# A change to a kernel

A Trainium2 kernel in Tile. Each change is traced through the code before it is run; then its result is given, and at the end why.

## The inputs

From the reference program:

~~~python
D_MODEL = 2048
BATCH = 1
SEQ = 256
DEPTH = 1
CHUNK = 64
Q_BLOCK = 128
N_MEM = 256
D_MIX = D_MODEL
FOX_HEADS = 8
FOX_HEAD_DIM = 128
FOX_WIDTH = FOX_HEADS * FOX_HEAD_DIM
HGRN_HEADS = 8
HGRN_KEY_DIM = 128
HGRN_VAL_DIM = (D_MIX - FOX_WIDTH) // HGRN_HEADS
HGRN_KEY_WIDTH = HGRN_HEADS * HGRN_KEY_DIM
HGRN_VAL_WIDTH = HGRN_HEADS * HGRN_VAL_DIM
IN_SPLIT_SIZES = (FOX_WIDTH, FOX_WIDTH, FOX_WIDTH, FOX_HEADS,
                  HGRN_KEY_WIDTH, HGRN_KEY_WIDTH, HGRN_VAL_WIDTH, HGRN_VAL_WIDTH)
N_IN = sum(IN_SPLIT_SIZES)
IN_SPLIT_POINTS = tuple(int(v) for v in np.cumsum(IN_SPLIT_SIZES)[:-1])
XATTN_HEADS = 4
XATTN_HEAD_DIM = D_MODEL // XATTN_HEADS
D_FF = ((8 * D_MODEL // 3 + 255) // 256) * 256
CONV_WIDTH = 3
LN_EPS = 1e-5
RMS_EPS = 1e-6
MASK_VALUE = -1e30
MIN_FORGET = 1e-6
DEEPNORM_ALPHA = (2 * DEPTH) ** 0.25
DEEPNORM_BETA = (8 * DEPTH) ** -0.25
kernel_name = 'hymba_fox_hgrn2_deepnorm_convffn_encoder'
_first_inputs = setup_inputs
~~~

The reference program's inputs, by name, type and shape:

~~~text
x: float32 [1, 256, 2048]
mem: float32 [1, 256, 2048]
w_in: float32 [1, 2048, 7176]
fox_f_bias: float32 [1, 8]
hgrn_lb_logits: float32 [1, 1024]
hgrn_norm_w: float32 [1, 1024]
w_out: float32 [1, 2048, 2048]
ln1_g: float32 [1, 2048]
ln1_b: float32 [1, 2048]
xq_w: float32 [1, 2048, 2048]
xk_w: float32 [1, 2048, 2048]
xv_w: float32 [1, 2048, 2048]
xo_w: float32 [1, 2048, 2048]
ln2_g: float32 [1, 2048]
ln2_b: float32 [1, 2048]
ffn_up: float32 [1, 2048, 11264]
conv_w: float32 [1, 3, 11264]
conv_b: float32 [1, 11264]
ffn_down: float32 [1, 5632, 2048]
ln3_g: float32 [1, 2048]
ln3_b: float32 [1, 2048]
~~~

## The kernel

This version passes the check below. Parts that the changes do not touch are left out, as marked.

~~~python
import math
from contextlib import ExitStack
import numpy as np
import concourse.bass as bass
import concourse.tile as tile
from concourse import mybir
from concourse._compat import with_exitstack
F32 = mybir.dt.float32
F32R = mybir.dt.float32r
I32 = mybir.dt.int32
U8 = mybir.dt.uint8
AF = mybir.ActivationFunctionType
ALU = mybir.AluOpType
AX = mybir.AxisListType
PSUM = bass.MemoryType.PSUM
DRAM = bass.MemoryType.DRAM
P = 128
D = 2048
S = 256
KD = D // P
DFF = 5632
NF = DFF // P
ALPHA = 2.0 ** 0.25
LN_EPS = 1e-5
RMS_EPS = 1e-6
MASK_VALUE = -1e30
MIN_FORGET = 1e-6
QSCALE = 128.0 ** -0.5
XSCALE = 512.0 ** -0.5
LEVELS = (8, 16, 32, 64)
RAW_BUFS = 3
UNITS = 38
HALVES = 2
PAIRS = NF // 2 // HALVES
SEVEN = ((5, 5), (6, 6))
SUMS_FROM = 76
AFFINE_ON_DVE = ((0, 1, 0), (0, 1, 1), (1, 0, 1))
LOWER_ON_POOL = ((0, 1, 1), (0, 2, 0), (0, 2, 1), (0, 3, 0), (0, 3, 1))
@with_exitstack
def tile_encoder_layer(ctx: ExitStack, tc: tile.TileContext, aps, out):
    nc = tc.nc
    wp = ctx.enter_context(tc.tile_pool(name="wp", bufs=1))
    up = ctx.enter_context(tc.tile_pool(name="up", bufs=1))
    cp = ctx.enter_context(tc.tile_pool(name="cp", bufs=1))
    tp = ctx.enter_context(tc.tile_pool(name="tp", bufs=1))
    ps = ctx.enter_context(tc.tile_pool(name="ps", bufs=1, space=PSUM))
    dp = ctx.enter_context(tc.tile_pool(name="dp", bufs=1, space=DRAM))
    def unit(shape, dtype=F32, name="u"):
        return up.tile(shape, dtype, name=name, tag="u", bufs=UNITS)
    def bank(name, tag):
        return ps.tile([P, 512], F32, name=name, tag=tag, bufs=4)
    def tmp(shape, name, bufs=2, dtype=F32):
        return tp.tile(shape, dtype, name=name, tag=name, bufs=bufs)
    def r3(ap, a):
        return ap.rearrange("p (a b) -> p a b", a=a)
    def flat(ap):
        return ap.rearrange("p a b -> p (a b)")
    def hold(inst, after):
        tc.add_manual_dep(inst.ins, after.ins.name, mybir.DependencyInfo(
            mybir.DependencyClass.NoSync, mybir.DependencyReason.DATA), reason="hold")
    def split(hi, lo, src, engine=nc.vector):
        nc.scalar.copy(hi, src)
        engine.tensor_tensor(lo, src, hi.bitcast(F32), op=ALU.subtract)
    def k_of(act, k):
        return act[k // 2][:, k % 2]
    program = []
    state = {"dma": 0, "split": 0, "ahead": 1, "slot": 0}
    loads = []
    class Load:
        def __init__(self, src, into=None, cols=2048):
            self.src, self.into, self.cols = src, into, cols
        def dma(self, pieces=1):
            self.raw = wp.tile([P, 2048], F32, name="raw", tag="raw", bufs=RAW_BUFS)
            n = self.cols // pieces
            for i in range(pieces):
                cols = slice(i * n, (i + 1) * n)
                state["load"] = nc.sync.dma_start(self.raw[:, cols], self.src[:, cols])
        def split(self):
            if self.into is not None:
                split_act(self.into, r3(self.raw, 8), 0, 8)
                return
            self.halves = []
            if self.cols % 1024:
                w = unit([P, 2, 512], F32R, name="wone")
                split(w[:, 0], w[:, 1], self.raw[:, 0:512])
                self.halves.append((w[:, 0], w[:, 1]))
            for c in range(self.cols % 1024, self.cols, 1024):
                hi = unit([P, 1024], F32R, name="whi")
                lo = unit([P, 1024], F32R, name="wlo")
                split(hi, lo, self.raw[:, c:c + 1024])
                self.halves.append((hi, lo))
    class LaterLoad(Load):
        def dma(self, pieces=1):
            self.src = self.src()
            super().dma(pieces)
    def fetch(dst, src):
        hold(nc.sync.dma_start(dst, src), state["load"])
    def split_act(act, raw, k0, k1):
        for k in range(k0, k1, 2):
            t = unit([P, 2, 2, S], F32R, name="act")
            split(t[:, :, 0], t[:, :, 1], raw[:, k - k0:k - k0 + 2])
            act.append(t)
    def slot(srcs, body, post=None, ahead=None):
        mine = [x if isinstance(x, Load) else Load(x) for x in srcs]
        loads.extend(mine)
        program.append(("slot", mine, len(loads), body, post, ahead))
    def then(fn):
        program.append(("do", fn))
    def background(make):
        program.append(("bg", make))
    def finish():
        program.append(("finish",))
    def set_ahead(n):
        program.append(("do", lambda: state.update(ahead=n)))
    pending, deferred = [], {}
    def later(fn, slots=1):
        deferred.setdefault(state["slot"] + slots, []).append(fn)
    def pump():
        while pending:
            try:
                next(pending[0])
                return
            except StopIteration:
                pending.pop(0)
    def advance(dma_to, split_to):
        while True:
            while state["dma"] < min(dma_to, state["split"] + RAW_BUFS, len(loads)):
                loads[state["dma"]].dma(2 if state["dma"] == 2 else 1)
                state["dma"] += 1
            if state["split"] >= min(split_to, len(loads)):
                return
            loads[state["split"]].split()
            state["split"] += 1
    def run():
        for entry in program:
            kind = entry[0]
            if kind == "do":
                entry[1]()
            elif kind == "bg":
                pending.append(entry[1]())
            elif kind == "finish":
                while pending:
                    pump()
                while deferred:
                    state["slot"] += 1
                    for fn in deferred.pop(state["slot"], []):
                        fn()
            else:
                _, mine, end, body, post, ahead = entry
                ahead = state["ahead"] if ahead is None else ahead
                advance(end + max(RAW_BUFS, ahead), end + ahead)
                if not body:
                    continue
                state["slot"] += 1
                pump()
                for fn in deferred.pop(state["slot"], []):
                    fn()
                make_sums(mine[0].halves[0][0][:, 0:1].bitcast(F32))
                body(*[m.halves for m in mine])
                if post:
                    post()
    def ft_steps(acc, halves, act, k0=0, k1=KD):
        def operands(k):
            hi, lo = halves[k // 8]
            cols = slice((k % 8) * P, (k % 8) * P + P)
            return hi[:, cols], lo[:, cols], k_of(act, k)
        for kk in range(k0, k1, KD):
            group = [(k, *operands(k)) for k in range(kk, min(kk + KD, k1))]
            for k, hi, _, x in group:
                nc.tensor.matmul(acc, lhsT=hi, rhs=flat(x), start=k == 0, stop=False)
            for k, _, lo, x in group:
                nc.tensor.matmul(acc[:, 0:S], lhsT=lo, rhs=x[:, 0], start=False, stop=k == KD - 1)
    def block_steps(acc, halves, act, k0, k1, t):
        ts = slice(t * P, t * P + P)
        for k in range(k0, k1):
# ... lines 176 to 186 left out
    def evac_ft(acc, dst):
        half = tmp([P, S], "half")
        nc.scalar.copy(half, acc[:, S:2 * S])
        nc.vector.tensor_tensor(dst, acc[:, 0:S], half, op=ALU.add)
    def product_ft(src, act, evac):
        cell = []
        def body(halves):
            cell.append(bank("acc", "g"))
            ft_steps(cell[0], halves, act)
        slot([src], body, lambda: evac(cell[0]))
    def products(srcs, act, evacs, steps=None):
        acc = []
        def body(*halves):
            acc.extend(bank("acc", "g") for _ in halves)
            for t in range(2 if steps else 1):
                for c in range(4):
                    for i, h in enumerate(halves):
                        if steps:
                            steps(t, c, i)
                            block_steps(acc[i], h, act, 4 * c, 4 * c + 4, t)
                        else:
                            ft_steps(acc[i], h, act, 4 * c, 4 * c + 4)
        def post():
            for a, evac in zip(acc, evacs):
                evac(a)
        slot(srcs, body, post, ahead=0 if steps else None)
    def tok_steps(acc, halves, act, ku, t, first, last):
        for j in range(4):
            hi, lo = halves[j // 2]
            cols = slice((j % 2) * 512, (j % 2) * 512 + 512)
            x = k_of(act, ku * 4 + j)
            ts = slice(t * P, t * P + P)
            nc.tensor.matmul(acc[t], lhsT=x[:, 0, ts], rhs=hi[:, cols], start=first and j == 0, stop=False)
            nc.tensor.matmul(acc[t], lhsT=x[:, 0, ts], rhs=lo[:, cols], start=False, stop=False)
            nc.tensor.matmul(acc[t], lhsT=x[:, 1, ts], rhs=hi[:, cols], start=False, stop=last and j == 3)
    def product_tok(srcs, act, evac, order=None, stagger=0, between=None, inside=None):
        order = order or list(range(len(srcs)))
        n = len(order)
        acc = []
        def body(i):
            def run_body(halves):
                if i == 0:
                    acc.extend(bank("acc", "g") for _ in range(2))
                for t in range(2):
                    tok_steps(acc, halves, act, order[i], t, i == 0, i == n - 1)
            return run_body
        def post():
            for t in range(2):
                evac(t, acc[t])
        def last_ones(*halves):
            for t in range(2):
                for i, h in enumerate(halves, n - stagger):
                    tok_steps(acc, h, act, order[i], t, False, i == n - 1)
                    if t == 1 and inside:
                        inside(n - 1 - i)
                evac(t, acc[t])
        for i in range(n - stagger):
            slot([srcs[order[i]]], body(i), post if i == n - 1 else None)
            if between:
                between(i)
        if stagger:
            slot([srcs[order[i]] for i in range(n - stagger, n)], last_ones, ahead=3 if inside else None)
    sums_to_make, made = [], {}
    def weight_sums(keys, src):
        def ops(key):
            w = src(key)
            t = dp.tile([P, 2048], F32, name=f"wsum{len(made)}")
            made[key] = t
            pool = nc.gpsimd
            yield lambda: pool.dma_start(r3(t[:, 0:1024], 2), w[:, 0:512].unsqueeze(1).broadcast_to((P, 2, 512)))
            yield lambda: pool.dma_start(t[:, 0:1024], w[:, 512:1536], accum_op=ALU.add)
            yield lambda: pool.dma_start(t[:, 1024:1536], t[:, 512:1024])
            yield lambda: pool.dma_start(t[:, 1024:1536], w[:, 512:1024], accum_op=ALU.add)
            yield lambda: pool.dma_start(t[:, 1536:2048], t[:, 1024:1536])
            yield lambda: pool.dma_start(t[:, 1536:2048], w[:, 1536:2048], accum_op=ALU.add)
        for i in range(0, len(keys), 4):
            for step in zip(*[list(ops(k)) for k in keys[i:i + 4]]):
                sums_to_make.extend(step)
    def make_sums(seen):
        if sums_to_make and state["slot"] >= SUMS_FROM:
            i = len(sums_to_make) % 8
            nc.vector.tensor_copy(marks[:, i:i + 1], seen)
            seen = nc.gpsimd.tensor_copy(marks[:, 8 + i:9 + i], marks[:, i:i + 1])
            hold(sums_to_make.pop(0)(), seen)
    def three(acc, x, w, start, stop):
        nc.tensor.matmul(acc, lhsT=x[0], rhs=w[0], start=start, stop=False)
        nc.tensor.matmul(acc, lhsT=x[0], rhs=w[1], start=False, stop=False)
        nc.tensor.matmul(acc, lhsT=x[1], rhs=w[0], start=False, stop=stop)
    def x_of(pair, t, kk):
        ts = slice(t * P, t * P + P)
        return pair[:, kk, 0, ts], pair[:, kk, 1, ts]
    def block_of(pair, i):
        cols = slice(i * 512, i * 512 + 512)
        return pair[0][:, cols], pair[1][:, cols]
    def columns_1024(pieces, sums, act, act_sums, seven, evac_early, evac, stagger):
        rest = [i for i in range(len(pieces)) if i not in seven]
        order, free = [], len(rest) - stagger
        for n, i in enumerate(seven):
            order += [i] + rest[n * free // len(seven):(n + 1) * free // len(seven)]
        order += rest[free:]
        one, two = {}, {}
        def into(d, key, tag):
            start = key not in d
            if start:
                d[key] = bank("acc", tag)
            return d[key], start
        def seven_body(i):
            def body(ws, ts):
                w11, (w22, w21) = ws[0], (block_of(ws[1], 0), block_of(ws[1], 1))
                (t1, t3), (t2, t4) = ([block_of(t, j) for j in range(2)] for t in ts)
                x, s = act[i], [(act_sums[i][:, 0, j], act_sums[i][:, 1, j]) for j in range(4)]
                stop = i == seven[-1]
                for key, a, b in ((1, x_of(x, 0, 0), w11), (5, s[0], t1), (6, s[1], t2), (7, s[2], t3)):
                    acc, start = into(one, key, "m")
                    three(acc, a, b, start, stop)
                for key, a, b in ((2, x_of(x, 0, 1), w21), (3, s[3], w22), (4, x_of(x, 1, 1), t4)):
                    acc, start = into(two, key, "g")
                    three(acc, a, b, start, False)
            return body
        def eight(ws, i, t, h, stop):
            acc, start = into(two, ((2, 3), (4, 8))[t][h], "g")
            for kk in range(2):
                three(acc, x_of(act[i], t, kk), block_of(ws[kk], 1 - h), start and kk == 0, stop and kk == 1)
        def eight_body(i):
            def body(ws):
                for t in range(2):
                    for h in range(2):
                        eight(ws, i, t, h, False)
            return body
        def last_body(*wss):
            ends = order[-stagger:]
            for t in range(2):
                for h in range(2):
                    for i, ws in zip(ends, wss):
                        eight(ws, i, t, h, i == ends[-1])
                    evac(t, h, two[((2, 3), (4, 8))[t][h]])
        for i in order[:-stagger]:
            if i in seven:
                slot([Load(pieces[i][:, 512:2048], cols=1536), LaterLoad(sums[i])], seven_body(i),
                     (lambda: evac_early(one)) if i == seven[-1] else None)
            else:
                slot([pieces[i]], eight_body(i))
        slot([pieces[i] for i in order[-stagger:]], last_body)
    ident = cp.tile([P, P], F32, name="ident")
    masks = cp.tile([P, 5, P], U8, name="masks")
    fbias = cp.tile([8, 1], F32, name="fbias")
    lb = cp.tile([P, 8], F32, name="lb")
    oml = cp.tile([P, 8], F32, name="oml")
    neg = cp.tile([P, 1], F32, name="neg")
    marks = cp.tile([P, 16], F32, name="marks")
    res = cp.tile([P, 2, D], F32, name="res")
    convp = cp.tile([P, 4, 2 * NF], F32, name="convp")
    hbuf = [cp.tile([P, S + 2], F32, name=f"hbuf{i}") for i in range(4)]
    ct = cp.tile([P, 2, 8], F32, name="ct")
    gbT = cp.tile([P, 2, KD], F32, name="gbT")
    stats = [cp.tile([P, 4, 6], F32, name=f"stats{t}") for t in range(2)]
    xT = []
    idle = cp.tile([P, P], mybir.dt.bfloat16, name="idle")
    nc.gpsimd.memset(idle, 0.0)
    def keep_warm(n):
        b = bank("warm", "m")
        for i in range(n):
            nc.tensor.matmul(b, lhsT=idle, rhs=idle.unsqueeze(1).broadcast_to((P, 4, P)), start=True, stop=True)
    def start():
        keep_warm(10)
        for w in loads[0:2]:
            w.raw = wp.tile([P, 2048], F32, name="raw", tag="raw", bufs=RAW_BUFS)
            w.halves = [(unit([P, 1024], F32R, name="whi"), unit([P, 1024], F32R, name="wlo")) for _ in range(2)]
        xraw = [unit([P, 4, S], name="xraw") for _ in range(4)]
        state["dma"] = state["split"] = 2
        def x(k0, k1):
            nc.sync.dma_start(xraw[k0 // 4][:, k0 % 4:k0 % 4 + k1 - k0], aps["xT"][:, k0:k1])
        def w(i, q):
            cols = slice(q * 512, (q + 1) * 512)
            nc.sync.dma_start(loads[i].raw[:, cols], loads[i].src[:, cols])
        def w_split(i, q):
            hi, lo = loads[i].halves[q // 2]
            cols = slice(q % 2 * 512, q % 2 * 512 + 512)
            split(hi[:, cols], lo[:, cols], loads[i].raw[:, q * 512:(q + 1) * 512])
        for q in range(4):
            x(4 * q, 4 * q + 2)
            w(0, q)
            x(4 * q + 2, 4 * q + 4)
            w(1, q)
        advance(3, 0)
        for q in range(4):
            split_act(xT, xraw[q][:, 0:2], 4 * q, 4 * q + 2)
            w_split(0, q)
            split_act(xT, xraw[q][:, 2:4], 4 * q + 2, 4 * q + 4)
            w_split(1, q)
# ... lines 377 to 417 left out
    def hgrn_products(g, d):
        w, wx = aps["w_ws"], aps["w_xs"]
        def into(key, j):
            def evac(acc):
                if key not in d:
                    d[key] = unit([P, 4, S], name=key)
                evac_ft(acc, d[key][:, j])
            return evac
        def tok_into(key, fn):
            def evac(t, acc):
                if key not in d:
                    d[key] = unit([P, 2, 512], name=key)
                fn(d[key][:, t], acc)
            return evac
# ... lines 432 to 442 left out
    def hgrn(g, d):
        F, Q, V, G = d["hz"], d["hq"], d["hv"], d["hg"]
# ... lines 445 to 448 left out
        K = unit([P, 4, S], name="hk")
        Kf = flat(K)
        nc.scalar.activation(Kf, Ff, AF.Sigmoid, scale=-1.0)
# ... lines 452 to 497 left out
        AT = unit([P, 2, 512], name="AT")
        hold(nc.gpsimd.memset(AT, 0.0), ready)
        yield
        def level(kk, qq):
            a = [bank("lev", "m") for _ in range(2)]
            for b in range(2):
                for j in range(4):
                    nc.tensor.matmul(a[b][:, j * P:(j + 1) * P], lhsT=kk[:, j, b * P:(b + 1) * P],
                                     rhs=qq[:, j, b * P:(b + 1) * P], start=True, stop=True)
            return a
        def place(a, m):
            for b in range(2):
                nc.vector.copy_predicated(r3(AT[:, b], 4), masks[:, m:m + 1].broadcast_to((P, 4, P)), r3(a[b], 4))
        def upper(t, h):
            return t.rearrange("p (n i) -> p n i", i=2 * h)[:, :, h:2 * h]
# ... lines 513 to 563 left out
        AO = unit([P, 512], name="AO")
        nc.scalar.copy(AO, off)
        yield
        Y = unit([P, 2, 512], name="hy")
# ... lines 568 to 602 left out
    def forget_weights():
        raw = unit([P, KD, 8], name="ffraw")
        fetch(raw, aps["w_ff"])
        for h in range(2):
            w = unit([P, 8, P], F32R, name="ffw")
            hold(nc.gpsimd.memset(w.bitcast(F32), 0.0), state["load"])
            ff_halves.append((w, raw[:, 8 * h:8 * h + 8]))
    def forget_product():
        for w, raw in ff_halves:
            split(w[:, :, 0:8], w[:, :, 32:40], raw)
        ff_acc.append(bank("ffacc", "g"))
        for k in range(KD):
            nc.tensor.matmul(ff_acc[0], lhsT=ff_halves[k // 8][0][:, k % 8], rhs=flat(k_of(xT, k)),
                             start=k == 0, stop=k == KD - 1)
    def forget_bias():
        acc = ff_acc[0]
# ... lines 619 to 644 left out
        scratch = dp.tile([1, 8 * S], F32, name="cscr")
# ... lines 646 to 655 left out
        yield
    def fox_products(g, d, between=None):
        w, wx = aps["w_ws"], aps["w_xs"]
        def q_into(j):
            def evac(acc):
                if j == 0:
                    d["fq"] = unit([P, 4, S], name="fq")
                half = tmp([P, S], "half")
                nc.scalar.activation(half, acc[:, S:2 * S], AF.Copy, scale=QSCALE)
                nc.vector.scalar_tensor_tensor(d["fq"][:, j], in0=acc[:, 0:S], scalar=QSCALE, in1=half,
                                               op0=ALU.mult, op1=ALU.add)
            return evac
        def k_into(j):
            def evac(acc):
                if j == 0:
                    d["fk"] = unit([P, 4, S], name="fk")
                evac_ft(acc, d["fk"][:, j])
            return evac
        def v_into(t, acc):
            if t == 0:
                d["fv"] = unit([P, 2, 512], name="fv")
            nc.scalar.copy(d["fv"][:, t], acc)
# ... lines 678 to 682 left out
    def fox(g, d):
        Q, K, V = d["fq"], d["fk"], d["fv"]
# ... lines 685 to 748 left out
    def add_residual(acc, c, t):
        z = res[:, t, c * 512:(c + 1) * 512]
        nc.vector.scalar_tensor_tensor(z, in0=z, scalar=ALPHA, in1=acc, op0=ALU.mult, op1=ALU.add)
        nc.vector.bn_stats(stats[t][:, c], z)
    def norm_params(t):
        mv = tmp([P, 2], "mv")
        v = tmp([P, 1], "lnv")
        nc.vector.bn_aggr(mv, stats[t])
        nc.vector.tensor_scalar(v, mv[:, 1:2], LN_EPS, None, ALU.add)
        rstd, state["norm"] = rsqrt(v, [P, 1], "ln")
        return mv, rstd
    def normalise(n, c, t):
        z = res[:, t, c * 512:(c + 1) * 512]
        mv, rstd = n["params"][t]
        gb = n["gb"][c]
        hold(nc.vector.scalar_tensor_tensor(z, in0=z, scalar=mv[:, 0:1], in1=gb[:, 0:512],
                                            op0=ALU.subtract, op1=ALU.mult), state["norm"])
        nc.vector.scalar_tensor_tensor(z, in0=z, scalar=rstd, in1=gb[:, 512:1024],
                                       op0=ALU.mult, op1=ALU.add)
    def load_gb(n, ln):
        for cc in range(4):
            b = unit([P, 1024], name="gb")
            fetch(b, aps["ln"][ln, cc:cc + 1].broadcast_to((P, 1024)))
            n["gb"].append(b)
    def block_output(w, pieces, act, n, ln, after=None, order=None, stagger=3, inside=None, affine=True):
        n["gb"], n["params"] = [], [None, None]
        def evac(c):
            def fn(t, acc):
                add_residual(acc, c, t)
                if c == 3:
                    n["params"][t] = norm_params(t)
                    if after:
                        after(t)
            return fn
        for c in range(4):
            product_tok([w[pieces * c + i] for i in range(pieces)], act, evac(c), order,
                        stagger=stagger if c == 3 else 0, inside=inside if c == 3 else None)
            if c == 1 and affine:
                then(lambda: load_gb(n, ln))
    def norm_transposed(n, act):
# ... lines 789 to 791 left out
        for c in range(4):
            yield
            tr = [bank("ntr", "m") for _ in range(2)]
            for i in range(2):
                for kk in range(2):
                    k = 4 * c + 2 * i + kk
                    for t in range(2):
                        nc.tensor.transpose(tr[i][:, kk * S + t * P:kk * S + (t + 1) * P],
                                            res[:, t, k * P:(k + 1) * P], ident)
            if c < 3:
                for t in range(2):
                    normalise(n, c + 1, t)
            for i in range(2):
                a = unit([P, 2, 2, S], F32R, name="act")
                split(a[:, :, 0], a[:, :, 1], r3(tr[i], 2))
                act.append(a)
    def standardise(n, c, t):
        z = res[:, t, c * 512:(c + 1) * 512]
        mv, rstd = n["params"][t]
        nc.vector.tensor_scalar(z, z, mv[:, 0:1], rstd, ALU.subtract, ALU.mult)
    def block_transposed(act, c, t):
        tr = bank("ntr", "m")
        for kk in range(4):
            k = 4 * c + kk
            nc.tensor.transpose(tr[:, kk * P:(kk + 1) * P], res[:, t, k * P:(k + 1) * P], ident)
        def parts():
            y = unit([P, 4, P], name="xf")
            for kk in range(4):
                k = 4 * c + kk
                g, b, x = gbT[:, 0, k:k + 1], gbT[:, 1, k:k + 1], tr[:, kk * P:(kk + 1) * P]
                if (t, c, kk // 2) in AFFINE_ON_DVE:
                    nc.vector.tensor_scalar(y[:, kk], x, g, b, ALU.mult, ALU.add)
                else:
                    nc.scalar.activation(y[:, kk], x, AF.Identity, bias=b, scale=g)
            yield
            for i in range(2):
                if t == 0:
                    act.append(unit([P, 2, 2, S], F32R, name="act"))
                a = act[2 * c + i][:, :, :, t * P:(t + 1) * P]
                split(a[:, :, 0], a[:, :, 1], y[:, 2 * i:2 * i + 2], nc.gpsimd if (t, c, i) in LOWER_ON_POOL else nc.vector)
            yield
        return parts()
    def affine(ln):
        for c in range(4):
            b = unit([P, 1024], name="gb")
            fetch(b, aps["ln"][ln, c:c + 1].broadcast_to((P, 1024)))
            yield
            for i, op in enumerate((ALU.mult, ALU.add)):
                for t in range(2):
                    z = res[:, t, c * 512:(c + 1) * 512]
                    nc.vector.tensor_tensor(z, z, b[:, i * 512:(i + 1) * 512], op=op)
                yield
    memT, x1T, oT, x2T = [], [], [], []
    KT, QT, V, PT = {}, {}, {}, {}
    def feature_into(d, h, j):
        def evac(acc):
            if j == 0:
                d[h] = []
            if j % 2 == 0:
                d[h].append(unit([P, 2, 2, S], F32R, name="act"))
            y = tmp([P, S], "cy", bufs=5)
            evac_ft(acc, y)
            t = d[h][j // 2]
            later(lambda: split(t[:, j % 2, 0], t[:, j % 2, 1], y))
        return evac
    def value_into(h):
        def evac(t, acc):
            if t == 0:
                V[h] = [unit([P, 2, 512], F32R, name="xv") for _ in range(2)]
            split(V[h][0][:, t], V[h][1][:, t], acc)
        return evac
    PARTS = ((0, 0), (0, 1), (1, 0))
    def scores(h):
        yield
        s = bank("xs", "m")
        for b in range(2):
            for j in range(4):
                for i, (x, y) in enumerate(PARTS):
                    nc.tensor.matmul(s[:, b * S:(b + 1) * S], lhsT=QT[h][j // 2][:, j % 2, x, b * P:(b + 1) * P],
                                     rhs=KT[h][j // 2][:, j % 2, y], start=j == 0 and i == 0, stop=j == 3 and i == 2)
        mx = tmp([P, 2], "xmx")
        sm = tmp([P, 2], "xsm")
        pr = unit([P, 2, S], name="xp")
        nc.vector.tensor_reduce(mx, r3(s, 2), axis=AX.X, op=ALU.max)
        nc.vector.tensor_scalar(mx, mx, -XSCALE, None, ALU.mult)
        for b in range(2):
            nc.scalar.activation(pr[:, b], s[:, b * S:(b + 1) * S], AF.Exp, bias=mx[:, b:b + 1], scale=XSCALE,
                                 accum_out=sm[:, b:b + 1])
        nc.vector.reciprocal(sm, sm)
        for b in range(2):
            nc.vector.tensor_scalar(pr[:, b], pr[:, b], sm[:, b:b + 1], None, ALU.mult)
        yield
        tr = bank("xtr", "m")
        for m in range(2):
            for b in range(2):
                nc.tensor.transpose(tr[:, m * S + b * P:m * S + (b + 1) * P], pr[:, b, m * P:(m + 1) * P], ident)
        PT[h] = unit([P, 2, 2, S], F32R, name="xpt")
        split(PT[h][:, 0], PT[h][:, 1], r3(tr, 2))
        yield
    def attend(h):
        yield
        for i in range(2):
            o = bank("xo", "m")
            for jj in range(2):
                e = slice((2 * i + jj) * P, (2 * i + jj + 1) * P)
                for m in range(2):
                    for n, (x, y) in enumerate(PARTS):
                        nc.tensor.matmul(o[:, jj * S:(jj + 1) * S], lhsT=V[h][x][:, m, e], rhs=PT[h][:, y, m],
                                         start=m == 0 and n == 0, stop=m == 1 and n == 2)
            t = unit([P, 2, 2, S], F32R, name="act")
            split(t[:, :, 0], t[:, :, 1], r3(o, 2))
            oT.append(t)
        yield
    class Part:
        def __init__(self, of, first):
            self.of, self.first = of, first
        def __getitem__(self, i):
            return self.of[self.first + i]
    gT, gate = [], {}
    gS, gated = {}, {}
    def conv(f, acc, done):
        h = hbuf[(2 * (f % NF) + f // NF) % 4]
        evac_ft(acc, h[:, 2:S + 2])
        y = tmp([P, S], "cy", bufs=5)
        def taps():
            nc.scalar.activation(y, h[:, 2:S + 2], AF.Identity, bias=convp[:, 3, f:f + 1], scale=convp[:, 2, f:f + 1])
            nc.vector.scalar_tensor_tensor(y, in0=h[:, 1:S + 1], scalar=convp[:, 1, f:f + 1], in1=y,
                                           op0=ALU.mult, op1=ALU.add)
            nc.vector.scalar_tensor_tensor(y, in0=h[:, 0:S], scalar=convp[:, 0, f:f + 1], in1=y,
                                           op0=ALU.mult, op1=ALU.add)
            later(lambda: done(y))
        later(taps)
    def ffn_a(f):
        def done(y):
            nc.scalar.activation(y, y, AF.Silu)
            gate[f] = y
        return lambda acc: conv(f, acc, done)
    def ffn_b(f):
        def done(y):
            p = f // 2
            if f % 2 == 0:
                gT.append(unit([P, 2, 2, S], F32R, name="act"))
                if p % PAIRS < max(SEVEN[p // PAIRS]):
                    gated[p] = unit([P, 4, S], name="gated")
            if p in gated:
                z = gated[p][:, f % 2]
            else:
                z = y
            nc.vector.tensor_tensor(z, gate[f], y, op=ALU.mult)
            split(gT[p][:, f % 2, 0], gT[p][:, f % 2, 1], z)
            if p in gated and f % 2:
                later(lambda: gate_sums(p))
        return lambda acc: conv(NF + f, acc, done)
    def gate_sums(p):
        x = gated[p]
        s = x[:, 2:4].rearrange("p a (b c) -> p (a b) c", b=2)
        x11, x21, x12, x22 = (x[:, k, t * P:t * P + P] for k in range(2) for t in range(2))
        for o, a, b, op in ((0, x21, x22, ALU.subtract), (2, x11, x21, ALU.subtract),
                            (1, s[:, 0], x11, ALU.subtract), (3, x12, s[:, 1], ALU.add)):
            nc.vector.tensor_tensor(s[:, o], a, b, op=op)
        gS[p] = unit([P, 2, 4, P], F32R, name="sums")
        split(gS[p][:, 0], gS[p][:, 1], s)
    def run_start():
        with tc.manual_schedule(engines={mybir.EngineType.Activation, mybir.EngineType.DVE}):
            start()
    then(run_start)
    dh, df = [{}, {}], [{}, {}]
    for g in range(2):
        hgrn_products(g, dh[g])
        background(lambda g=g: hgrn(g, dh[g]))
    then(forget_weights)
    fox_products(0, df[0])
    then(forget_product)
    background(forget_bias)
    background(lambda: fox(0, df[0]))
    def mem_between(i):
        if i % 2 == 0:
            slot([Load(flat(aps["memT"][:, 4 * i:4 * i + 8]), into=memT)], None)
    fox_products(1, df[1], mem_between)
    background(lambda: fox(1, df[1]))
    for h in range(4):
        for j in range(4):
            product_ft(aps["xk"][4 * h + j], memT, feature_into(KT, h, j))
    finish()
    n1, n2, n3 = {}, {}, {}
    block_output(aps["w_out"], 4, mix, n1, 0, order=[2, 3, 0, 1])
    background(lambda: norm_transposed(n1, x1T))
    for h in range(2):
        product_tok([aps["xv"][4 * h + i] for i in range(4)], memT, value_into(h))
    finish()
    for h in range(4):
        for j in range(4):
            product_ft(aps["xq"][4 * h + j], x1T, feature_into(QT, h, j))
        background(lambda h=h: scores(h))
    for h in range(4):
        if h >= 2:
            product_tok([aps["xv"][4 * h + i] for i in range(4)], memT, value_into(h))
        background(lambda h=h: attend(h))
    chunks = [{}, {}]
    def after_block(t):
        if t == 0:
            for c in range(4):
                standardise(n2, c, 0)
    def transpose(t, *cs):
        for c in cs:
            chunks[t][c] = block_transposed(x2T, c, t)
    def advance_chunks(t, *cs):
        for c in cs:
            next(chunks[t][c])
    def inside(left):
        if left == 1:
            transpose(0, 0, 1, 2, 3)
            advance_chunks(0, 0, 1, 0, 1, 2, 2, 3, 3)
    def norm_steps(t, c, i):
        if (t, c, i) == (0, 3, 1):
            standardise(n2, 0, 1)
            transpose(1, 0)
            advance_chunks(1, 0, 0)
            standardise(n2, 1, 1)
        elif (t, c, i) == (1, 0, 0):
            standardise(n2, 2, 1)
            transpose(1, 1)
            advance_chunks(1, 1, 1)
            standardise(n2, 3, 1)
        elif (t, i) == (1, 0) and c < 3:
            transpose(1, c + 1)
            advance_chunks(1, c + 1, c + 1)
            if c == 2:
                advance(0, state["split"] + 1)
    block_output(aps["xo"], 4, oT, n2, 1, after=after_block, inside=inside, affine=False)
    products([aps["up"][0], aps["up"][NF], aps["up"][1]], x2T, [ffn_a(0), ffn_b(0), ffn_a(1)], norm_steps)
    background(lambda: affine(1))
    def final(t):
        for c in range(4):
            normalise(n3, c, t)
            nc.sync.dma_start(out[t * P:(t + 1) * P, c * 512:(c + 1) * 512], res[:, t, c * 512:(c + 1) * 512])
    def down_piece(key):
        half, g, p = key
        return aps["down"][(2 * half + g) * PAIRS + p]
    def down(half):
        if half:
            n3["gb"], n3["params"] = [], [None, None]
        for g in range(2):
            def z_of(t, h, g=g):
                return res[:, t, (2 * g + h) * 512:(2 * g + h + 1) * 512]
            def early(b, z=z_of):
                def add(t, h, x, op=ALU.add):
                    y = z(t, h)
                    nc.vector.scalar_tensor_tensor(y, in0=y, scalar=1.0 if half else ALPHA, in1=x,
                                                   op0=ALU.mult, op1=op)
                def add_more(t, h, x, op):
                    nc.vector.tensor_tensor(z(t, h), z(t, h), x, op=op)
                u = unit([P, 2, 512], name="usum")
                nc.scalar.copy(u[:, 0], b[1])
                add(0, 0, b[1])
                add(0, 1, b[5])
                add(1, 1, b[5])
                nc.vector.tensor_tensor(u[:, 0], u[:, 0], b[6], op=ALU.add)
                nc.vector.tensor_tensor(u[:, 1], u[:, 0], b[7], op=ALU.add)
                add_more(0, 1, u[:, 0], ALU.subtract)
                add(1, 0, u[:, 1])
                add_more(1, 1, u[:, 1], ALU.subtract)
            def evac(t, h, acc, g=g, z=z_of):
                y = z(t, h)
                nc.vector.tensor_tensor(y, y, acc, op=ALU.add)
                if half:
                    nc.vector.bn_stats(stats[t][:, 2 * g + h], y)
                    if g == 1 and h == 1:
                        n3["params"][t] = norm_params(t)
                        final(t)
            columns_1024([down_piece((half, g, p)) for p in range(PAIRS)],
                         [lambda key=(half, g, p): made[key] for p in range(PAIRS)],
                         Part(gT, half * PAIRS), Part(gS, half * PAIRS), list(range(SEVEN[half][g])), early, evac,
                         4 if half and g else 2)
            if half and g == 0:
                then(lambda: load_gb(n3, 2))
    for half in range(HALVES):
        first, end = half * 2 * PAIRS, (half + 1) * 2 * PAIRS
        set_ahead(2)
        for f in range(max(1, first), end):
            if f > 1:
                product_ft(aps["up"][f], x2T, ffn_a(f))
            product_ft(aps["up"][NF + f], x2T, ffn_b(f))
        down(half)
    weight_sums([(half, g, p) for half in range(HALVES) for g in range(2) for p in range(SEVEN[half][g])], down_piece)
    run()
def _by_feature(w):
    k, f = w.shape
    return w.reshape(k // P, P, f // P, P).transpose(2, 1, 0, 3).reshape(f // P, P, k)
def _by_column(w):
    k, c = w.shape
    return w.reshape(k // 512, 4, P, c // 512, 512).transpose(3, 0, 2, 1, 4).reshape(-1, P, 2048)
def _by_block(w):
    w = w.reshape(HALVES, PAIRS, 2, P, 2, 2, 512).transpose(0, 4, 1, 3, 2, 5, 6)
    return w[:, :, :, :, (0, 0, 1, 1), (1, 0, 1, 0)].reshape(-1, P, 2048)
def _masks():
    s, t = np.meshgrid(np.arange(P), np.arange(P), indexing="ij")
    m = [(s // (2 * h) == t // (2 * h)) & (s % (2 * h) < h) & (t % (2 * h) >= h) for h in LEVELS[:3]]
    m.append((s // 8 == t // 8) & (s <= t))
    m.append(t > s)
    return np.ascontiguousarray(np.stack(m, axis=1).astype(np.int32))
def _layout(i):
    w = i["w_in"][0]
    fq, fk, fv = w[:, 0:1024], w[:, 1024:2048], w[:, 2048:3072]
    ff = w[:, 3072:3080]
    hq, hf, hi, hg = (w[:, 3080 + 1024 * n:4104 + 1024 * n] for n in range(4))
    halves = [slice(0, 512), slice(512, 1024)]
    a = {}
    a["xT"] = i["x"][0].T.reshape(KD, P, S).transpose(1, 0, 2)
    a["x"] = i["x"][0]
    a["memT"] = i["mem"][0].T.reshape(KD, P, S).transpose(1, 0, 2)
    a["w_ws"] = np.concatenate([_by_feature(m[:, h]) for h in halves for m in (hf, hq, fq, fk)])
    a["w_xs"] = np.concatenate([_by_column(m[:, h]) for h in halves for m in (hi, hg, fv)])
    a["w_ff"] = ff.reshape(KD, P, 8).transpose(1, 0, 2)
    a["f_bias"] = i["fox_f_bias"][0].reshape(8, 1)
    a["lb_logits"] = i["hgrn_lb_logits"][0].reshape(8, P).T
    a["norm_w"] = i["hgrn_norm_w"][0].reshape(1, 1024)
    a["w_out"] = _by_column(i["w_out"][0])
    a["xq"] = _by_feature(i["xq_w"][0])
    a["xk"] = _by_feature(i["xk_w"][0])
    a["xv"] = _by_column(i["xv_w"][0])
    a["xo"] = _by_column(i["xo_w"][0])
    a["up"] = _by_feature(i["ffn_up"][0])
    a["down"] = _by_block(i["ffn_down"][0])
    conv = np.concatenate([i["conv_w"][0], i["conv_b"]])
    a["conv"] = conv.reshape(4, 2 * NF, P).transpose(2, 0, 1)
    ln = [np.stack([i[f"ln{n}_g"][0].reshape(4, 512), i[f"ln{n}_b"][0].reshape(4, 512)], axis=1) for n in (1, 2, 3)]
    a["ln"] = np.stack(ln).reshape(3, 4, 1024)
    a["ln2T"] = np.stack([i["ln2_g"][0].reshape(KD, P), i["ln2_b"][0].reshape(KD, P)]).transpose(2, 0, 1)
    a["ident"] = np.eye(P, dtype=np.float32)
    a["masks"] = _masks()
    return {k: np.ascontiguousarray(v) for k, v in a.items()}
def kernel(**inputs):
    import concourse.bacc as bacc
    from concourse.bass_utils import run_bass_kernel_spmd
    arrays = {f"in_{k}_dram": v for k, v in _layout({k: np.asarray(v) for k, v in inputs.items()}).items()}
    nc = bacc.Bacc("TRN2", target_bir_lowering=False, num_devices=1)
    aps = {k[3:-5]: nc.dram_tensor(k, v.shape, mybir.dt.from_np(v.dtype), kind="ExternalInput").ap()
           for k, v in arrays.items()}
    out = nc.dram_tensor("out_0_dram", (S, D), F32, kind="ExternalOutput").ap()
    with tile.TileContext(nc) as tc:
        tile_encoder_layer(tc, aps, out)
    r = run_bass_kernel_spmd(nc, [arrays], core_ids=[0])
    return r.results[0]["out_0_dram"].reshape(1, S, D)
~~~

## The check

Each version is built for the chip and then run in the instruction-level simulator with its race detector on. The run must end, and the outputs must be finite and agree with the reference within bounds. A version can fail by a data race, a semaphore race, a deadlock, NaN or inf, wrong values, a read of memory that it has not written, or a refusal by the build. The simulator fills memory that was never written with NaN and refuses most reads of bytes that still belong to an earlier tile. Tile gives a tile its slot at its first write; tiles of one tag take their slots in the order in which the code first writes them, while other ready work may be reordered; a deadlock over slots is found when the kernel is built.

## Change 1, to the kernel above

~~~diff
--- before.py
+++ after.py
@@ -33,7 +33,8 @@
 HALVES = 2
 PAIRS = NF // 2 // HALVES
 SEVEN = ((5, 5), (6, 6))
-SUMS_FROM = 76
+SEVEN_XO = 3
+SUMS_FROM = 10
 AFFINE_ON_DVE = ((0, 1, 0), (0, 1, 1), (1, 0, 1))
 LOWER_ON_POOL = ((0, 1, 1), (0, 2, 0), (0, 2, 1), (0, 3, 0), (0, 3, 1))
 @with_exitstack
@@ -278,7 +279,7 @@
     def block_of(pair, i):
         cols = slice(i * 512, i * 512 + 512)
         return pair[0][:, cols], pair[1][:, cols]
-    def columns_1024(pieces, sums, act, act_sums, seven, evac_early, evac, stagger):
+    def columns_1024(pieces, sums, act, act_sums, seven, evac_early, evac, stagger, inside=None):
         rest = [i for i in range(len(pieces)) if i not in seven]
         order, free = [], len(rest) - stagger
         for n, i in enumerate(seven):
@@ -319,14 +320,16 @@
                 for h in range(2):
                     for i, ws in zip(ends, wss):
                         eight(ws, i, t, h, i == ends[-1])
+                        if inside and t == 1 and h == 1:
+                            inside(len(ends) - 2 - ends.index(i))
                     evac(t, h, two[((2, 3), (4, 8))[t][h]])
         for i in order[:-stagger]:
             if i in seven:
                 slot([Load(pieces[i][:, 512:2048], cols=1536), LaterLoad(sums[i])], seven_body(i),
-                     (lambda: evac_early(one)) if i == seven[-1] else None)
+                     (lambda: evac_early(one)) if i == seven[-1] else None, ahead=2)
             else:
-                slot([pieces[i]], eight_body(i))
-        slot([pieces[i] for i in order[-stagger:]], last_body)
+                slot([pieces[i]], eight_body(i), ahead=2)
+        slot([pieces[i] for i in order[-stagger:]], last_body, ahead=3 if inside else 2)
     ident = cp.tile([P, P], F32, name="ident")
     masks = cp.tile([P, 5, P], U8, name="masks")
     fbias = cp.tile([8, 1], F32, name="fbias")
@@ -841,7 +844,7 @@
                     z = res[:, t, c * 512:(c + 1) * 512]
                     nc.vector.tensor_tensor(z, z, b[:, i * 512:(i + 1) * 512], op=op)
                 yield
-    memT, x1T, oT, x2T = [], [], [], []
+    memT, x1T, oT, x2T, oS = [], [], [], [], []
     KT, QT, V, PT = {}, {}, {}, {}
     def feature_into(d, h, j):
         def evac(acc):
@@ -888,6 +891,15 @@
         PT[h] = unit([P, 2, 2, S], F32R, name="xpt")
         split(PT[h][:, 0], PT[h][:, 1], r3(tr, 2))
         yield
+    def pair_sums(x):
+        s = x[:, 2:4].rearrange("p a (b c) -> p (a b) c", b=2)
+        x11, x21, x12, x22 = (x[:, k, t * P:t * P + P] for k in range(2) for t in range(2))
+        for o, a, b, op in ((0, x21, x22, ALU.subtract), (2, x11, x21, ALU.subtract),
+                            (1, s[:, 0], x11, ALU.subtract), (3, x12, s[:, 1], ALU.add)):
+            nc.vector.tensor_tensor(s[:, o], a, b, op=op)
+        sums = unit([P, 2, 4, P], F32R, name="sums")
+        split(sums[:, 0], sums[:, 1], s)
+        return sums
     def attend(h):
         yield
         for i in range(2):
@@ -899,7 +911,13 @@
                         nc.tensor.matmul(o[:, jj * S:(jj + 1) * S], lhsT=V[h][x][:, m, e], rhs=PT[h][:, y, m],
                                          start=m == 0 and n == 0, stop=m == 1 and n == 2)
             t = unit([P, 2, 2, S], F32R, name="act")
-            split(t[:, :, 0], t[:, :, 1], r3(o, 2))
+            if len(oT) < SEVEN_XO:
+                x = unit([P, 4, S], name="xsum")
+                nc.scalar.copy(x[:, 0:2], r3(o, 2))
+                split(t[:, :, 0], t[:, :, 1], x[:, 0:2])
+                oS.append(pair_sums(x))
+            else:
+                split(t[:, :, 0], t[:, :, 1], r3(o, 2))
             oT.append(t)
         yield
     class Part:
@@ -943,14 +961,7 @@
                 later(lambda: gate_sums(p))
         return lambda acc: conv(NF + f, acc, done)
     def gate_sums(p):
-        x = gated[p]
-        s = x[:, 2:4].rearrange("p a (b c) -> p (a b) c", b=2)
-        x11, x21, x12, x22 = (x[:, k, t * P:t * P + P] for k in range(2) for t in range(2))
-        for o, a, b, op in ((0, x21, x22, ALU.subtract), (2, x11, x21, ALU.subtract),
-                            (1, s[:, 0], x11, ALU.subtract), (3, x12, s[:, 1], ALU.add)):
-            nc.vector.tensor_tensor(s[:, o], a, b, op=op)
-        gS[p] = unit([P, 2, 4, P], F32R, name="sums")
-        split(gS[p][:, 0], gS[p][:, 1], s)
+        gS[p] = pair_sums(gated[p])
     def run_start():
         with tc.manual_schedule(engines={mybir.EngineType.Activation, mybir.EngineType.DVE}):
             start()
@@ -1002,6 +1013,26 @@
         if left == 1:
             transpose(0, 0, 1, 2, 3)
             advance_chunks(0, 0, 1, 0, 1, 2, 2, 3, 3)
+    def z_of(g):
+        return lambda t, h: res[:, t, (2 * g + h) * 512:(2 * g + h + 1) * 512]
+    def early_into(z, scale):
+        def early(b):
+            def add(t, h, x):
+                y = z(t, h)
+                nc.vector.scalar_tensor_tensor(y, in0=y, scalar=scale, in1=x, op0=ALU.mult, op1=ALU.add)
+            def add_more(t, h, x, op):
+                nc.vector.tensor_tensor(z(t, h), z(t, h), x, op=op)
+            u = unit([P, 2, 512], name="usum")
+            nc.scalar.copy(u[:, 0], b[1])
+            add(0, 0, b[1])
+            add(0, 1, b[5])
+            add(1, 1, b[5])
+            nc.vector.tensor_tensor(u[:, 0], u[:, 0], b[6], op=ALU.add)
+            nc.vector.tensor_tensor(u[:, 1], u[:, 0], b[7], op=ALU.add)
+            add_more(0, 1, u[:, 0], ALU.subtract)
+            add(1, 0, u[:, 1])
+            add_more(1, 1, u[:, 1], ALU.subtract)
+        return early
     def norm_steps(t, c, i):
         if (t, c, i) == (0, 3, 1):
             standardise(n2, 0, 1)
@@ -1018,7 +1049,18 @@
             advance_chunks(1, c + 1, c + 1)
             if c == 2:
                 advance(0, state["split"] + 1)
-    block_output(aps["xo"], 4, oT, n2, 1, after=after_block, inside=inside, affine=False)
+    n2["params"] = [None, None]
+    for g in range(2):
+        def xo_evac(t, h, acc, g=g):
+            y = z_of(g)(t, h)
+            nc.vector.tensor_tensor(y, y, acc, op=ALU.add)
+            nc.vector.bn_stats(stats[t][:, 2 * g + h], y)
+            if g == 1 and h == 1:
+                n2["params"][t] = norm_params(t)
+                after_block(t)
+        columns_1024([aps["xo"][8 * g + p] for p in range(8)], [lambda key=("xo", g, p): made[key] for p in range(8)],
+                     oT, oS, list(range(SEVEN_XO)), early_into(z_of(g), ALPHA), xo_evac, 3 if g else 2,
+                     inside if g else None)
     products([aps["up"][0], aps["up"][NF], aps["up"][1]], x2T, [ffn_a(0), ffn_b(0), ffn_a(1)], norm_steps)
     background(lambda: affine(1))
     def final(t):
@@ -1027,31 +1069,14 @@
             nc.sync.dma_start(out[t * P:(t + 1) * P, c * 512:(c + 1) * 512], res[:, t, c * 512:(c + 1) * 512])
     def down_piece(key):
         half, g, p = key
+        if half == "xo":
+            return aps["xo"][8 * g + p]
         return aps["down"][(2 * half + g) * PAIRS + p]
     def down(half):
         if half:
             n3["gb"], n3["params"] = [], [None, None]
         for g in range(2):
-            def z_of(t, h, g=g):
-                return res[:, t, (2 * g + h) * 512:(2 * g + h + 1) * 512]
-            def early(b, z=z_of):
-                def add(t, h, x, op=ALU.add):
-                    y = z(t, h)
-                    nc.vector.scalar_tensor_tensor(y, in0=y, scalar=1.0 if half else ALPHA, in1=x,
-                                                   op0=ALU.mult, op1=op)
-                def add_more(t, h, x, op):
-                    nc.vector.tensor_tensor(z(t, h), z(t, h), x, op=op)
-                u = unit([P, 2, 512], name="usum")
-                nc.scalar.copy(u[:, 0], b[1])
-                add(0, 0, b[1])
-                add(0, 1, b[5])
-                add(1, 1, b[5])
-                nc.vector.tensor_tensor(u[:, 0], u[:, 0], b[6], op=ALU.add)
-                nc.vector.tensor_tensor(u[:, 1], u[:, 0], b[7], op=ALU.add)
-                add_more(0, 1, u[:, 0], ALU.subtract)
-                add(1, 0, u[:, 1])
-                add_more(1, 1, u[:, 1], ALU.subtract)
-            def evac(t, h, acc, g=g, z=z_of):
+            def evac(t, h, acc, g=g, z=z_of(g)):
                 y = z(t, h)
                 nc.vector.tensor_tensor(y, y, acc, op=ALU.add)
                 if half:
@@ -1061,7 +1086,8 @@
                         final(t)
             columns_1024([down_piece((half, g, p)) for p in range(PAIRS)],
                          [lambda key=(half, g, p): made[key] for p in range(PAIRS)],
-                         Part(gT, half * PAIRS), Part(gS, half * PAIRS), list(range(SEVEN[half][g])), early, evac,
+                         Part(gT, half * PAIRS), Part(gS, half * PAIRS), list(range(SEVEN[half][g])),
+                         early_into(z_of(g), 1.0 if half else ALPHA), evac,
                          4 if half and g else 2)
             if half and g == 0:
                 then(lambda: load_gb(n3, 2))
@@ -1073,7 +1099,8 @@
                 product_ft(aps["up"][f], x2T, ffn_a(f))
             product_ft(aps["up"][NF + f], x2T, ffn_b(f))
         down(half)
-    weight_sums([(half, g, p) for half in range(HALVES) for g in range(2) for p in range(SEVEN[half][g])], down_piece)
+    weight_sums([("xo", g, p) for g in range(2) for p in range(SEVEN_XO)]
+                + [(half, g, p) for half in range(HALVES) for g in range(2) for p in range(SEVEN[half][g])], down_piece)
     run()
 def _by_feature(w):
     k, f = w.shape
@@ -1081,8 +1108,8 @@
 def _by_column(w):
     k, c = w.shape
     return w.reshape(k // 512, 4, P, c // 512, 512).transpose(3, 0, 2, 1, 4).reshape(-1, P, 2048)
-def _by_block(w):
-    w = w.reshape(HALVES, PAIRS, 2, P, 2, 2, 512).transpose(0, 4, 1, 3, 2, 5, 6)
+def _by_block(w, halves):
+    w = w.reshape(halves, -1, 2, P, 2, 2, 512).transpose(0, 4, 1, 3, 2, 5, 6)
     return w[:, :, :, :, (0, 0, 1, 1), (1, 0, 1, 0)].reshape(-1, P, 2048)
 def _masks():
     s, t = np.meshgrid(np.arange(P), np.arange(P), indexing="ij")
@@ -1110,9 +1137,9 @@
     a["xq"] = _by_feature(i["xq_w"][0])
     a["xk"] = _by_feature(i["xk_w"][0])
     a["xv"] = _by_column(i["xv_w"][0])
-    a["xo"] = _by_column(i["xo_w"][0])
+    a["xo"] = _by_block(i["xo_w"][0], 1)
     a["up"] = _by_feature(i["ffn_up"][0])
-    a["down"] = _by_block(i["ffn_down"][0])
+    a["down"] = _by_block(i["ffn_down"][0], HALVES)
     conv = np.concatenate([i["conv_w"][0], i["conv_b"]])
     a["conv"] = conv.reshape(4, 2 * NF, P).transpose(2, 0, 1)
     ln = [np.stack([i[f"ln{n}_g"][0].reshape(4, 512), i[f"ln{n}_b"][0].reshape(4, 512)], axis=1) for n in (1, 2, 3)]
~~~

### Trace

1. Hunks in order.
- Constants: `SEVEN_XO = 3`; `SUMS_FROM` 76 to 10, which moves the GpSimd DMA chain into the DRAM `wsum` tiles.
- `columns_1024` gains `inside`.
- `last_body` calls `inside`; its slots get fixed `ahead` 2, 2 and 3-or-2; touches tags "u", "raw", "g", "m".
- New list `oS`.
- `pair_sums` is factored out; one `sums` unit, tag "u".
- `attend`: new `xsum` unit and a sums unit for the first three `oT` pairs.
- `gate_sums` calls `pair_sums`.
- `z_of`, `early_into` are hoisted; `res`, `usum`.
- The `xo` product moves from `block_output` to `columns_1024`; `stats`, `n2`.
- `down_piece` learns "xo"; `down` uses the hoisted helpers.
- `weight_sums` gets six "xo" keys in front.
- `_by_block(w, halves)` lays out `xo` and `down`.

2. Layout. `xo_w` has 2048×2048 elements; the fixed dims give 1·2·128·2·2·512 = 524288, so -1 is 8. Pieces are ordered (g, pair), 16 of them, matching `8 * g + p`. For `down`, -1 is 11 = PAIRS. Blocks are (kk0,h1), (kk0,h0), (kk1,h1), (kk1,h0), and `block_of(ws[kk], 1 - h)` picks accordingly. `oT[i]` holds features (2i+jj)·128 per head, pair index 2h+i, shape [P,kk,hi/lo,S], the same as `x_of` expects. Indices agree.

3. `attend`. For `len(oT)` = 0, 1, 2: `nc.scalar.copy(x[:, 0:2], r3(o, 2))` reads PSUM on ScalarE, which is legal. `pair_sums` writes s0 from x21, x22, s2 from x11, x21, then s1 from s0, then s3 from s1, so every part of `x[:, 2:4]` is written before `split` reads it. `oS` gets three entries, and `seven` is [0,1,2].

4. Are the `made` keys there in time? `LaterLoad.dma` evaluates `made[key]` during `run()`. `weight_sums` runs earlier and `list(ops(k))` sets every key. Closed.

5. Are the sums traced before their loads? One op is popped per slot with a body from `SUMS_FROM`. Keys go in groups of 4, 24 ops a group, 28 keys, 168 ops. The xo keys lie in groups 0 and 1, done at slot 10+47 = 57. The printed slots before the xo product: xk 16, w_out 16+14−16+... counted as 4+4+4+2 = 14, xv 8, xq 16, xv 8, a total of 62, before the left-out hgrn and fox slots. That exceeds 57 plus the lookahead. For `down`: key n of the old list ended near 76+24·(n//4+1)−1; it now ends by 10+24·((n+6)//4+1)−1, at most 10+48 offset against 76, which is earlier by 18 or more, while the xo phase shrinks from 14 slots to 7+6 = 13. Closed. `seen` reads `halves[0][0][:, 0:1]`, which `advance` has split for that slot.

6. Order lists. g=0: rest [3..7], free 3, order 0,3,1,4,2,5,6,7, ends 6,7. g=1: free 2, order 0,1,3,2,4,5,6,7, ends 5,6,7. Piece 0 opens one[1,5,6,7] on "m" and two[2,3,4] on "g"; the first `eight_body` opens two[8]. Each tag holds 4 of 4 banks until `evac_early` and `last_body`.

7. When do `attend(2)` and `attend(3)` run? The program is: bg scores(3), bg attend(0), bg attend(1), 4 xv slots, bg attend(2), 4 xv slots, bg attend(3), then xo slots with no `finish()`. `pump` advances to one yield per slot, and passes on after `StopIteration`. `scores` has 3 yields and `attend` 2. scores(0..2) each finish inside the next four xq slots. Pumps in xv h=2: scores(3) yield 1, scores, transpose, then attend(0) yield 1. Pumps in xv h=3: attend(0) body, attend(1) yield 1, attend(1) body (oT has 4, oS has 3), attend(2) yield 1. Xo slot 1: attend(2) body, traced before the slot's body, so its `xo` banks on "m" come first. Xo slot 2: attend(3) yield 1. Xo slot 3: attend(3) body.

8. Python indexing holds: slot 1 needs act[0], slot 2 act[3], slot 3 act[1], slot 4 act[4], and act[6], act[7] only in slot 7.

9. Is a bank free on "m" for attend(3)? In slot 1, `into(one, key, "m")` for keys 1, 5, 6, 7 writes four tiles of `bank(..., bufs=4)`. They are written again in slot 3 (piece 1) and slot 5 (piece 2, `stop = i == seven[-1]`), and read by `evac_early(one)` after slot 5. In slot 3, before the body, attend(3) does `o = bank("xo", "m")` and writes it with matmuls. Tiles of tag "m" are first written in code order: one[1], one[5], one[6], one[7], then `o`. So `o` needs one of the four to be released.

10. Does that release depend on `o`? Release needs piece 1 and piece 2 matmuls and the early evacuation. Their operands are oT[1], oT[2], oS[1], oS[2] and weight halves, none of which read `o`. If other ready work is reordered past the stalled `o`, the cycle could only close through slot order of a tag. Tag "u" is that tag. attend(3) first writes `t = unit(..., name="act")` in `split(t[:, :, 0], t[:, :, 1], r3(o, 2))`, which reads `o`, during slot 3's pump. `usum` is first written in slot 5's post: `nc.scalar.copy(u[:, 0], b[1])`, also tag "u". It comes later in code order than `t`, so it cannot be written before `t`.

11. The cycle. one[1] is read by that copy into `usum`; one[6] and one[7] are read by adds into `u`. Only one[5] is read solely into `res`, by `add(0, 1, b[5])` and `add(1, 1, b[5])`. It still needs piece 2's matmuls. Loads are numbered L0,L1 (piece 0), L2 (3), L3,L4 (1), L5 (4), L6,L7 (2). At slot 3, `advance` splits up to end+2 = 7, that is through L6, before the pump. L7, the sums for piece 2, is split at slot 4 (end 6, to 8), after attend(3)'s `t`. Key 5 uses `t1` from `ts`, the halves of L7, which are tag "u" units first written after `t`. So one[5] waits on L7's split, the split waits on `t`, `t` waits on `o`, and `o` waits on a release of one[1,5,6,7]. Keys 6 and 7 use L7 too, and key 1 waits on `usum`. No bank of the four can be freed.

12. Remaining places. `inside(len(ends) - 2 - index)` gives 1, 0, −1 for g=1; it fires once at t=1, h=1, after `evac(0,1)` has standardised row block 0, and takes four "m" banks when `one` is already evacuated. `early_into` applies `scale` once to each of the four blocks. The fixed `ahead` raises "u" pressure against 38 slots; the total is not formed here.

13. Weighing. The slot cycle of steps 9 to 11 follows from printed lines and from first-write order within tags "m" and "u", on every schedule, and a slot deadlock is found at build, ahead of any race or value check. Extra "u" pressure would end the same way. The expected result is a deadlock reported by the build.

Verdict before the run: it deadlocks (chance of passing: 6 in 100).

### Result

The version deadlocked.

~~~text
DeadlockException: Deadlock detected!
Tile xo_6746 (needed by I-6747, InstMatmult from kernel.py::911) is waiting for a slot of tag 'm' of pool 'ps' (bufs=4); all of that tag's slots are held by acc_6661, acc_6665, acc_6669, acc_6673.
Tile raw_6841 (needed by I-6842, InstDMACopy from kernel.py::78) is waiting for a slot of tag 'raw' (without tag= or offset=, a tile's tag is its name) of pool 'wp' (bufs=3); all of that tag's slots are held by raw_6729, raw_6802, raw_6839.
If the tiles on a line above must be live at the same time, raise bufs= for their tag or give some of them another tag.
  line 1159, in kernel: with tile.TileContext(nc) as tc:
~~~

## Trying a fix

Steps 9 to 11 found it: xo_6746 is `o` of attend(3), and acc_6661, acc_6665, acc_6669 and acc_6673 are `one`. The raw_6841 line follows from the stalled split. The repair traces both remaining attend bodies before the first `one` bank opens.

~~~diff
--- before.py
+++ after.py
@@ -1050,4 +1050,5 @@
             if c == 2:
                 advance(0, state["split"] + 1)
+    finish()
     n2["params"] = [None, None]
     for g in range(2):
~~~

The `finish()` entry drains attend(2) and attend(3) after V[3] is written and before piece 0 opens its four "m" banks, so no `xo` tile queues behind `one`. Only L0 is split before it. Estimated "u" use in the xo phase peaks near 34 of 38, with 24 weight units in its last slot. The remaining risks are a fault in left-out lines and the early sums chain, which the deadlock hid; neither shows in the printed code. Chance of passing: 86 in 100.

The patched version passed the check.

The run confirms that the kernel builds and agrees with the reference once both attend bodies are traced first; the patched version was not run on a chip. The patch cures the fault and keeps the seven-product `xo`. It gives up the interleaving of those two bodies with the `xo` slots. The peak of 34 "u" units stays an estimate.

## Why change 1 failed

The deciding rule comes from the stated check: tiles of one tag are first written in code order, each needing a free slot. Before change 1 the attend bodies overlapped `block_output`, whose accumulators use tag "g", so tag "m" stayed free for `o`. Raising `bufs` has no room: "g" and "m" already take eight banks, the number that the Trainium skill's page "PSUM — Partial Sum Buffer" gives.

On a chip. The build stops while the instructions are being ordered, so no program exists and nothing reaches a chip.

The trace in hindsight. Steps 7, 9 and 11 decided it, and they hold: the pump count, the banks held across the slots, and the split of piece 2's sums after `t`.

Step 5 did not count the left-out hgrn and fox slots, which could only add to its margin. Step 12 did not total tag "u". The patched version passes the check, so at the build its 38 units suffice, and in the simulator its sums are written in time and its layout gives right values. The message lists no wait for a "u" slot, so the link through `t` remains an inference from the ordering rule.

To carry over. When a change makes a run of slots hold every bank of a PSUM tag, count the `pump` calls to find which background generators are still pending. Check whether one of them asks for that tag before the banks are evacuated, and whether the evacuation needs anything that waits for that request, be it a reader of the tile or a tile of another tag first written after that reader's output. Only then is it a deadlock; otherwise the request just waits.
